# A change to a kernel

A Trainium2 kernel in raw Bass. Each change is traced through the code before it is run; then its result is given, and at the end why.

## The inputs

From the reference program:

~~~python
D_MODEL = 1024
BATCH = 1
SEQ = 256
DEPTH = 2
HEAD_DIM = 64
HEADS_PER_GROUP = 8
DILATION_GROUPS = ((128, 1), (512, 4), (2048, 16))
N_GROUPS = len(DILATION_GROUPS)
ATTN_WIDTH = N_GROUPS * HEADS_PER_GROUP * HEAD_DIM
ATTN_OUT_WIDTH = HEADS_PER_GROUP * HEAD_DIM
CONV_CH = D_MODEL
CONV_WIDTH = 31
D_FF = ((8 * D_MODEL // 3 + 255) // 256) * 256
IN_WIDTH = 3 * ATTN_WIDTH + 2 * CONV_CH + 2 * D_MODEL
ROPE_THETA = 10000.0
Q_BLOCK = 128
EPS = 1e-6
NEG = -1e30
RNN_WIDTH = 1024
RNN_BLOCKS = 16
RNN_CONV = 4
LRU_C = 8.0
NSA_HEADS = 16
NSA_KV_HEADS = 4
GQA_REP = NSA_HEADS // NSA_KV_HEADS
CMP_BLOCK = 32
CMP_STRIDE = 16
CMP_HIDDEN = 128
SLC_BLOCK = 64
SLC_TOPK = 4
WINDOW = 256
Q_CHUNK = 64
FORCE_BONUS = 1.0e4
ROPE_THETA_2 = 500000.0
ROPE_DIM = HEAD_DIM // 4
SC_WIDTH = D_MODEL
SC_CONV = 3
D_FF_2 = 2816
FFN_CONV = 3
NEG_2 = -1e30
AB_SPLITS = (RNN_WIDTH, RNN_WIDTH, NSA_HEADS * HEAD_DIM) + (NSA_KV_HEADS * HEAD_DIM,) * 6 + (3 * NSA_HEADS,)
def setup_inputs(seed=0):
    out = dict(first_inputs(seed))
    for name, value in second_inputs(seed + 1).items():
        if name != "x":
            out[name + "_2"] = value
    return out
def setup_inputs(seed=0):
    import zlib
    import numpy as np
    out = dict(_drawn_inputs(seed))
    spreads = {}
    factors = {'ffn1_norm': 2.679,
     'mix_norm': 3.199,
     'q_norm': 8.0,
     'k_norm': 8.0,
     'conv_ln_g': 2.694,
     'ffn2_norm': 3.201,
     'norm_ffn_post_2': 3.105,
     'lru_b_r_2': 8.0,
     'lru_b_i_2': 8.0,
     'cmp_pe_k_2': 45.493,
     'cmp_pe_v_2': 8.0,
     'sc_conv_b_2': 6.031,
     'ffn_conv_b_2': 3.492}
    for name, (base, spread) in spreads.items():
        noise = np.random.default_rng([zlib.crc32(name.encode()), seed]).standard_normal(out[name].shape)
        drawn = base * np.exp(spread * noise) if base else spread * noise
        out[name] = __import__('jax').numpy.asarray(drawn.astype(out[name].dtype))
    for name, factor in factors.items():
        out[name] = (out[name] * factor).astype(out[name].dtype)
    return out
~~~

## The kernel

This version passes the check below. Parts that the changes do not touch are left out, as marked.

~~~python
import math
from contextlib import ExitStack
import numpy as np
import concourse.bass as bass
from concourse import mybir
ALU = mybir.AluOpType
ACT = mybir.ActivationFunctionType
F32 = mybir.dt.float32
F32R = mybir.dt.float32r
X_AXIS = mybir.AxisListType.X
P = 128
D_MODEL = 1024
SEQ = 256
DEPTH = 2
KT = D_MODEL // P
TT = SEQ // P
D_FF = 2816
FT = D_FF // P
HD = 64
GROUPS = 3
GH = 8
GT = GH * HD // P
QT = GROUPS * GT
CONV_TAPS = 31
CONV_PAD = CONV_TAPS // 2
EPS = 1e-6
NEG = -1e30
NSA_HEADS = 16
NSA_KV = 4
NSA_REP = NSA_HEADS // NSA_KV
NSA_TILES = NSA_HEADS * HD // P
RNN_TAPS = 4
SHORT_TAPS = 3
CMP_BLOCK = 32
CMP_STRIDE = 16
N_CMP = (SEQ - CMP_BLOCK) // CMP_STRIDE + 1
HALF_BLOCK = CMP_STRIDE // 2
CMP_ROOM = 32
SCALE = 1.0 / math.sqrt(HD)
MOD_PARTS = 6
RAW = 6
MOD_BUF = 3
SPLIT = 3
TILE = KT * P
TAPS_GLU, TAPS_QK, TAPS_V, TAPS_HEADS = 8, 6, 6, 6
UNIT_GATES = 12
class Count:
    def __init__(self):
        self.count, self.now, self.per, self.before = {}, None, {}, {}
    def next(self, sem, k=1):
        self.count[sem.name] = n = self.count.get(sem.name, 0) + k
        return n if self.now is None else self.now * self.per[sem.name] + n
    def last(self, sem):
        return self.count[sem.name]
    def skip(self, sem, k):
        self.count[sem.name] = self.count.get(sem.name, 0) + k
    def turn(self, i, per):
        self.now, self.per = i, {sem.name: k for sem, k in per}
        self.before = {name: self.count.get(name, 0) for name in self.per}
    def turned(self, number):
        for name, k in self.per.items():
            asked = self.count.get(name, 0) - self.before[name]
            assert asked == k, (name, asked, k)
            self.count[name] = self.before[name] + k * number
        self.now = None
# ... lines 66 to 82 left out
VEC, N_VEC = vector_columns()
TABLES, N_TAB = {}, 0
# ... lines 85 to 93 left out
NORM_TAB = P + 2
def residue_order():
    return np.arange(SEQ).reshape(SEQ // 4, 2, 2).transpose(1, 0, 2).reshape(-1)
def shape_tables():
# ... lines 98 to 121 left out
    t["cos"] = np.tile(np.cos(ang).T, (4, 1))[:, order]
    t["sin"] = np.tile(np.sin(ang).T, (4, 1))[:, order]
# ... lines 124 to 127 left out
    c[:2 * half] = np.tile(np.cos(ang).T, (2, 1))
    s[:2 * half] = np.tile(np.sin(ang).T, (2, 1))
    t["cos16"], t["sin16"] = np.tile(c, (2, 1)), np.tile(s, (2, 1))
# ... lines 131 to 148 left out
def build(nc, x_in, weights, vecs_in, tables_in, bv_in, mod_in, out):
    with ExitStack() as ctx:
        def sb(name, *shape, dt=F32):
            return ctx.enter_context(nc.sbuf_tensor(name, [P, *shape], dt))
        def sem(name):
            return ctx.enter_context(nc.semaphore(name))
# ... lines 155 to 170 left out
        modv = sb("modv", DEPTH, MOD_PARTS, KT)
# ... lines 172 to 178 left out
        ARENA = 20750
# ... lines 180 to 240 left out
        bank = [ctx.enter_context(nc.psum_tensor(f"bank{i}", [P, 512], F32)) for i in range(8)]
        UP = 4
        def half(b, k):
            return bank[b][:, k * SEQ:(k + 1) * SEQ]
        def two(ap):
            return ap.rearrange("p (a b) -> p a b", a=2)
        def tab(name):
            at, width = TABLES[name]
            return tabs[:, at:at + width]
        def vec(name, l, k=0, width=1):
            at = VEC[name, l] + k
            return vecs[:, at:at + width]
        def rows(ap, n):
            return ap[:, None, :].broadcast_to([P, n, ap.shape[-1]])
        def cols(ap, n):
            return ap[:, :, None].broadcast_to([P, ap.shape[1], n])
# ... lines 257 to 273 left out
        dve_link = sem("dve_result_written")
# ... lines 275 to 281 left out
        x_ready = sem("x_tiles_updated")
        y_pair = sem("mixer_output_pair_taken")
        y_down = sem("ffn_output_bank_taken")
        gate_ready = sem("activated_gate_ready")
        gate_copied = sem("gate_tile_copied")
        gate_convolved = sem("gate_tile_convolved")
        hid_ready = sem("hidden_tile_ready")
        down_full = sem("down_bank_full")
        v_bias_full = sem("v_bias_loaded")
        high_ready = sem("high_part_ready")
        h_high = sem("normed_tile_high_part_ready")
        hm_full = sem("head_mean_in_psum")
        hm_root = sem("head_root_ready")
        head_recip = sem("head_reciprocal_root_ready")
        spread_full = sem("head_roots_spread_in_psum")
        rot_full = sem("rotated_in_psum")
        rot_free = sem("rotation_bank_free")
        qk_ready = sem("q_or_k_pair_ready")
        conv_link = sem("conv_tap_added")
        conv_ready = sem("convolution_ready")
        cmean_full = sem("conv_mean_in_psum")
        centred = sem("conv_centred")
        csq_ready = sem("conv_squares_ready")
        cvar_full = sem("conv_variance_in_psum")
        croot = sem("conv_root_ready")
        cnorm = sem("conv_normed")
        csilu = sem("conv_activated")
        sc_full = sem("scores_in_psum")
        sc_free = sem("scores_taken")
        smax = sem("score_maximum_ready")
        p_ready = sem("probabilities_ready")
        pt_full = sem("probabilities_turned_in_psum")
        pt_ready = sem("probabilities_turned_ready")
# ... lines 315 to 336 left out
        mod_col_full = sem("mod_columns_in_psum")
        mod_ready = sem("mod_vectors_ready")
# ... lines 339 to 367 left out
        N_TILES = weights.shape[0]
# ... lines 369 to 399 left out
        def _(pe):
            w = Count()
            state = {"tile": 0, "pair": 0, "mod": 0, "release": False}
            owed = [None, None]
            pe.wait_ge(x_loaded, w.next(x_loaded, 32))
            def mm(o, lhs, rhs, start=True, stop=True, sig=None, share=False):
                ins = pe.matmul(o, lhs, rhs, start=start, stop=stop, skip_group_check=share)
                if sig is not None:
                    ins.then_inc(sig, 1)
                elif state["release"]:
                    ins.then_inc(w_used, 1)
                    state["release"] = False
                return ins
# ... lines 413 to 417 left out
            def slot_done():
                assert not state["release"]
                state["release"] = True
# ... lines 421 to 440 left out
            def normed_pair(b):
# ... lines 442 to 449 left out
                for c, n in enumerate(tiles):
# ... lines 451 to 455 left out
                    slot_done()
            def column_pair(each=None, frees="pair", order=range(KT), between=None):
                b = pair_bank(frees)
                if each is h_ready:
                    normed_pair(b)
                    return
                column(half(b, 0), each, order=order)
                if between is not None:
                    between()
                column(half(b, 1), sig=pair_full, order=order)
            def mean_squares():
                for kt in range(KT):
                    pe.wait_ge(sq_ready, w.next(sq_ready))
                    mm(half(6, 0), tab("mean_all"), work[:, kt, :], kt == 0, kt == KT - 1,
                       stat_full if kt == KT - 1 else None)
            def ffn(mod=False):
                def down(j, par, last=False):
                    n = slot()
                    pe.wait_ge(hid_ready, w.next(hid_ready))
                    for m in range(KT):
                        product(half(m // 2, m % 2), n, m, hid_hi[:, par, :], hid_lo[:, par, :],
                                j == 0 and m % 2 == 0, last, down_full if last and m % 2 else None, share=True)
                    slot_done()
                column_pair(h_ready, None)
                if mod:
                    mod_tiles(2)
                column_pair(None, None)
                if mod:
                    mod_cols()
                down(0, 0)
                t0, p0 = state["tile"], state["pair"]
                with pe.Fori(0, (FT - 2) // 2) as i:
                    w.turn(i, [(s, 2) for s in lo_ready] + [(hid_ready, 2)])
                    for s in range(2):
                        column_pair(None, None)
                        down(1, (1 + s) % 2)
                w.turned((FT - 2) // 2)
                state["tile"], state["pair"] = t0 + 3 * (FT - 2), p0 + FT - 2
                down(FT - 1, (FT - 1) % 2, last=True)
            def token_product(o, tok, kt, n, at, first, last, sig=None):
                mm(o, h_hi[:, kt, tok], w_hi[:, n, at], first, False, share=True)
                mm(o, h_lo[:, kt, tok], w_hi[:, n, at], False, False, share=True)
                mm(o, h_hi[:, kt, tok], w_lo[:, n, at], False, last, sig, share=True)
            def token_pair():
                b = pair_bank()
                for c in range(2):
                    n = slot()
                    for tt in range(TT):
                        for k in range(KT // 2):
                            last = c == 1 and k == KT // 2 - 1
                            token_product(bank[b][:, tt * SEQ:(tt + 1) * SEQ], slice(tt * P, (tt + 1) * P),
                                          c * KT // 2 + k, n, slice(k * SEQ, (k + 1) * SEQ),
                                          (c, tt, k) == (0, 0, 0), last, pair_full if last and tt == TT - 1 else None)
                    slot_done()
            def branch_gates():
                b = pair_bank()
                n = slot()
                for tt in range(TT):
                    for kt in range(KT):
                        token_product(bank[b][:, tt * SEQ:tt * SEQ + 3 * NSA_HEADS], slice(tt * P, (tt + 1) * P), kt, n,
                                      slice(kt * P, kt * P + 3 * NSA_HEADS), (tt, kt) == (0, 0), kt == KT - 1,
                                      pair_full if (tt, kt) == (TT - 1, KT - 1) else None)
                slot_done()
            def turn(o, src, sig=None):
                ins = pe.transpose(o, src, tab("identity"))
                if sig is not None:
                    ins.then_inc(sig, 1)
            def first_mixer(l):
                if l == 0:
                    pe.wait_ge(tabs_loaded, w.next(tabs_loaded, 16))
                for m in range(KT):
                    column_pair(h_ready if m == 0 else None)
                    if m == 0:
                        mod_tiles(2)
                    if m == 1:
                        mod_cols()
                def qk_stats(i):
                    k = i % 2
                    pe.wait_ge(owed[k], w.next(owed[k]))
                    owed[k] = None
                    if i >= 1:
                        pe.wait_ge(rot_free, w.next(rot_free))
                    for c in range(2):
                        for qt in range(TT):
                            at = 4 * TT * (i % 2) + (c * TT + qt) * 2
                            mm(bank[2][:, at:at + 2], sq_buf[:, i % 2, c * SEQ + qt * P:c * SEQ + (qt + 1) * P],
                               tab("mean_head")[:, 0:P:HD], sig=hm_full if (c, qt) == (1, TT - 1) else None)
                    mm(bank[7][:, :], tab("rot"), z_buf[:, i % 2, :], sig=rot_full)
                def spread_roots(i):
                    pe.wait_ge(head_recip, w.next(head_recip))
                    if i >= 1:
                        pe.wait_ge(qk_ready, w.next(qk_ready))
                    for c in range(2):
                        for qt in range(TT):
                            for par in range(2):
                                at = (c * TT + qt) * 2 + par
                                mm(bank[6][par * HD:(par + 1) * HD, (c * TT + qt) * P:(c * TT + qt + 1) * P],
                                   head_roots[:, i % 2, at:at + 1].broadcast_to([P, HD]), tab("identity"),
                                   sig=spread_full if (c, qt, par) == (1, TT - 1, 1) else None)
                for i in range(QT):
                    column_pair(between=(lambda: spread_roots(i - 2)) if i >= 2 else None)
                    if i >= 1:
                        qk_stats(i - 1)
                    if i in (QT // 2, QT - 3):
                        mod_tiles(3, 3)
                mod_tiles(2, 3)
                for i in range(QT // 2):
                    token_pair()
                    if i == 0:
                        spread_roots(QT - 2)
                        qk_stats(QT - 1)
                    if i == 1:
                        spread_roots(QT - 1)
                    if i == 2:
                        mod_cols(3)
                pe.wait_ge(qk_ready, w.next(qk_ready))
                w.skip(rot_free, 1)
                def scores(u):
                    hd, qt = u // TT, u % TT
                    p0 = HD * (hd % 2)
                    if u >= 2:
                        pe.wait_ge(smax, w.next(smax))
                    for g in range(GROUPS):
                        k0, k1 = (0, SEQ) if g == 0 else (qt * P, (qt + 1) * P)
                        at = 0 if g == 0 else SEQ + (g - 1) * P
                        mm(bank[u % 2][:, at:at + k1 - k0],
                           qf[p0:p0 + HD, g * GT + hd // 2, qt * P:(qt + 1) * P],
                           kf[p0:p0 + HD, g * GT + hd // 2, k0:k1], sig=sc_full if g == GROUPS - 1 else None)
                def turns(u):
                    pe.wait_ge(p_ready, w.next(p_ready))
# ... lines 586 to 607 left out
                pe.wait_ge(smax, w.next(smax, 2))
                column_pair()
                pe.wait_ge(ytm_ready, w.next(ytm_ready))
                for qt in range(TT):
                    for b in range(GT):
                        turn(bank[2 + qt][:, b * P:(b + 1) * P], y_tm[:, qt, b * P:(b + 1) * P],
                             yt_full if (qt, b) == (TT - 1, GT - 1) else None)
                mod_tiles(2)
                column_pair()
                pe.wait_ge(conv_ready, w.next(conv_ready))
                for kt in range(KT):
                    mm(half(6, 0), tab("mean_all"), conv[:, kt, :], kt == 0, kt == KT - 1,
                       cmean_full if kt == KT - 1 else None)
                mod_tiles(2)
                pe.wait_ge(ya_ready, w.next(ya_ready))
                for i in range(KT // 2):
# ... lines 624 to 630 left out
                    if i == 1:
                        pe.wait_ge(csq_ready, w.next(csq_ready))
                        for kt in range(KT):
                            mm(half(6, 1), tab("mean_all"), work[:, kt, :], kt == 0, kt == KT - 1,
                               cvar_full if kt == KT - 1 else None)
                        mod_tiles(2)
                mod_tiles(2)
                pe.wait_ge(csplit, w.next(csplit, 2))
                column_pair(order=list(range(GT, KT)) + list(range(GT)))
                mod_cols()
                for i in range(1, KT // 2):
                    column_pair(order=list(range(GT, KT)) + list(range(GT)))
                for i in range(KT // 2):
                    column_pair(gmix_ready if i == 0 else None, res_pair)
            def mod_tiles(count, b=7):
                for _ in range(count):
                    n = state["mod"]
                    part, kt = divmod(n, KT)
                    state["mod"] += 1
                    if n == 0:
                        pe.wait_ge(c_ready, w.next(c_ready))
                    if kt == 0 and part:
                        pe.wait_ge(mod_ready, w.next(mod_ready))
                    pe.wait_ge(mod_w_full[n % MOD_BUF], w.next(mod_w_full[n % MOD_BUF], 16))
                    blocks = mod_w[:, n % MOD_BUF, :].rearrange("p (h j c) -> p j h c", h=2, j=4)
                    for j in range(4):
                        rows = slice(j * P // 4, (j + 1) * P // 4)
                        mm(bank[b][rows, 0:2 * P].rearrange("p (h c) -> p h c", h=2), c_act[:, kt, :], blocks[:, j],
                           kt == 0, kt == KT - 1, mod_w_used if j == 3 else None)
                    if kt == KT - 1:
                        pe.wait_ge(mod_w_used, n + 1)
                        pe.sem_inc(mod_row_full, 1)
            def mod_cols(b=7):
                pe.wait_ge(mod_row_taken, w.next(mod_row_taken))
                for h in range(2):
                    mm(bank[b][:, 2 * P + 4 * h:2 * P + 4 * h + 4], mod_rows[:, h * P:(h + 1) * P], tab("pick"),
                       sig=mod_col_full if h else None)
            def recurrent_nsa_mixer():
                column_pair(h_ready)
                mod_tiles(2)
                column_pair()
                mod_cols()
                column_pair()
                column_pair()
                for kind in range(2):
                    for g in range(NSA_KV):
                        mm(half(2 * kind + g // 2, g % 2), tab(f"dup{g % 2}"),
                           zk[:, kind, (g // 2) * SEQ:(g // 2 + 1) * SEQ],
                           sig=kdup_full if g == NSA_KV - 1 else None)
                column_pair()
                column_pair()
                def q_rotated(i):
                    if i >= 2:
                        pe.wait_ge(qrot_free, w.next(qrot_free))
                    mm(bank[6 + i % 2][:, :], tab("rot16"), qn[:, 2 * i:2 * i + 2, :].rearrange("p a b -> p (a b)"),
                       sig=qrot_full)
                def k_rotated(kind):
                    for g in range(NSA_KV):
                        src = zk[:, kind, (g // 2) * SEQ:(g // 2 + 1) * SEQ]
# ... lines 690 to 692 left out
                for i in range(4):
                    column_pair()
                    if i >= 2:
                        q_rotated(i - 2)
                for i in range(2):
                    column_pair()
                    q_rotated(2 + i)
                pe.wait_ge(kcs_ready, w.next(kcs_ready))
                for i in range(4):
                    column_pair()
                    if i == 1:
                        k_rotated(0)
# ... lines 705 to 745 left out
                for i in range(KT // 2):
                    column_pair(yrnn_ready if i == 0 else None)
                def q_half(src, hd, qt):
                    p0 = HD * (hd % 2)
                    return src[p0:p0 + HD, hd // 2, qt * P:(qt + 1) * P]
# ... lines 751 to 808 left out
                    for k in range(4):
                        qt, f = b // 2, (b % 2) * 4 + k
                        turn(bank[b][:, k * P:(k + 1) * P], y2t[:, qt, f * P:(f + 1) * P],
                             yfm_full if k == 3 else None)
                pe.wait_ge(yfm_ready, w.next(yfm_ready))
                for i in range(KT // 2):
                    column_pair(None, y_pair)
            def short_conv_mixer():
                for m in range(KT):
                    column_pair(h_ready if m == 0 else None)
                for i in range(KT // 2):
                    column_pair(None, vc_sum)
                for i in range(KT // 2):
                    column_pair(bgv_ready if i == 0 else None, y_pair)
            for l in range(DEPTH):
                mean_squares()
                if l:
                    mod_tiles(2)
                    mod_cols()
                    mod_tiles(6)
                ffn(l > 0)
                mod_tiles(3)
                mean_squares()
                mod_tiles(3)
                first_mixer(l)
                mod_tiles(3)
                mean_squares()
                mod_tiles(3)
                ffn(True)
                mod_tiles(3)
                mean_squares()
                mod_tiles(3)
            for l in range(DEPTH):
                mean_squares()
                if l == 0:
                    mod_tiles(2)
                    mod_cols()
                    mod_tiles(6)
                recurrent_nsa_mixer() if l == 0 else short_conv_mixer()
                mean_squares()
                mean_squares()
                ffn()
                mean_squares()
            assert state["mod"] == DEPTH * MOD_PARTS * KT
            assert state["tile"] == N_TILES, (state["tile"], N_TILES)
        @block.scalar
        def _(act):
            w = Count()
            state = {"pair": 0, "tile": 0, "split": 0}
            act_f = nc.scalar.activation
            def first_vectors():
                act_f(c_act[:, :, :], cols(vec("c", 0, 0, KT), P // 4), ACT.Silu).then_inc(c_ready, 1)
                act.wait_ge(lam_ready, w.next(lam_ready))
                act_f(tiny[:, 1, :], tiny[:, 0, :], ACT.Exp, scale=-1.0).then_inc(lam_exp, 1)
# ... lines 863 to 870 left out
            def next_pair(tiles=2, wait=True):
                state["tile"] += tiles
                high_parts(state["tile"] + 1)
                if wait:
                    act.wait_ge(pair_full, w.next(pair_full))
                else:
                    w.skip(pair_full, 1)
                b = UP + state["pair"] % 2
                state["pair"] += 1
                return b, pair_free[b - UP]
# ... lines 881 to 887 left out
            def norm(ready, shift):
                squares(x, ready)
                for kt in range(KT):
                    act.wait_ge(scaled, w.next(scaled))
                    act_f(h_hi[:, kt, :], work[:, kt, :], ACT.Identity,
                          bias=shift[:, kt:kt + 1] if shift is not None else 0.0).then_inc(h_high, 1)
                w.skip(h_ready, KT)
            def split_high(raw, ready):
                for i in range(0, KT, 2):
                    act.wait_ge(ready, w.next(ready))
                    act_f(h_hi[:, i:i + 2, :], raw[:, i:i + 2, :], ACT.Copy).then_inc(high_ready, 1)
            def ffn_steps(step):
                t0 = state["tile"]
                high_parts(t0 + 2)
                with act.Fori(0, FT // 2 - 1) as i:
                    w.turn(i, [(pair_full, 2), (gate_convolved, 2 * (step is conv_step)), (w_used, 6)]
                           + [(s, 16) for s in w_full])
                    for j in range(2):
                        step(j, t0 + 3 * j)
                        high_parts(t0 + 3 * j + 5)
                w.turned(FT // 2 - 1)
                state["split"] += 3 * (FT - 4)
                for j in range(FT - 2, FT):
                    step(j % 2, t0 + 3 * j)
                    high_parts(min(t0 + 3 * j + 5, t0 + 3 * FT + 1))
                state["tile"], state["pair"] = t0 + 3 * FT, state["pair"] + FT
            def plain_step(par, t):
                act.wait_ge(pair_full, w.next(pair_full))
                act_f(gate_a[:, par, :], half(UP + par, 0), ACT.Silu).then_inc(gate_ready, 1)
# ... lines 917 to 942 left out
                def head_root(i):
                    act.wait_ge(hm_full, w.next(hm_full))
                    act_f(head_roots[:, i % 2, :], bank[2][:, 4 * TT * (i % 2):4 * TT * (i % 2 + 1)], ACT.Sqrt,
                          bias=tab("eps")).then_inc(hm_root, 1)
# ... lines 947 to 964 left out
                def exponential(u):
                    act_f(probs[:, u % 2, :], scores_s[:, u % 2, :], ACT.Exp, bias=nmax[:, u:u + 1], scale=-1.0,
                          accum_out=rsum[:, u:u + 1]).then_inc(p_ready, 1)
# ... lines 968 to 1099 left out
            def short_conv_mixer():
                for m in range(KT):
                    b, _ = next_pair()
                    act_f(gate_a[:, m % 2, :], half(b, 0), ACT.Copy).then_inc(gate_copied, 1)
                for i in range(KT // 2):
                    next_pair(wait=i == KT // 2 - 1)
                split_high(vconv, vc_sum)
                for i in range(KT // 2):
                    next_pair(wait=False)
# ... lines 1109 to 1136 left out
        def _(dve):
# ... lines 1138 to 1140 left out
            def first_vectors():
                lam = vec("lam", 0, 0, KT)
                v.scalar_tensor_tensor(tiny[:, 0, :], lam, -1.0, lam, ALU.mult, ALU.max).then_inc(lam_ready, 1)
                v.tensor_scalar(tiny[:, 5, :], lam, -1.0, 0.0, ALU.mult, ALU.max).then_inc(dve_link, 1)
                dve.wait_ge(dve_link, w.next(dve_link))
                dve.wait_ge(lam_exp, w.next(lam_exp))
                e, s, q, r = tiny[:, 1, :], tiny[:, 2, :], tiny[:, 3, :], tiny[:, 4, :]
                v.tensor_scalar(s, e, 2.0, None, ALU.add).then_inc(dve_link, 1)
                dve.wait_ge(dve_link, w.next(dve_link))
                v.reciprocal(s, s).then_inc(dve_link, 1)
                dve.wait_ge(dve_link, w.next(dve_link))
                v.tensor_tensor(s, s, e, ALU.mult).then_inc(dve_link, 1)
                dve.wait_ge(dve_link, w.next(dve_link))
                v.tensor_tensor(q, s, s, ALU.mult).then_inc(dve_link, 1)
                dve.wait_ge(dve_link, w.next(dve_link))
                v.tensor_scalar(r, q, 1.0 / 17, None, ALU.mult).then_inc(dve_link, 1)
                dve.wait_ge(dve_link, w.next(dve_link))
                for odd in range(15, 1, -2):
                    v.scalar_tensor_tensor(r, r, 1.0 / odd, q, ALU.add, ALU.mult).then_inc(dve_link, 1)
                    dve.wait_ge(dve_link, w.next(dve_link))
                v.scalar_tensor_tensor(r, r, 1.0, s, ALU.add, ALU.mult).then_inc(dve_link, 1)
                dve.wait_ge(dve_link, w.next(dve_link))
                v.scalar_tensor_tensor(r, r, 2.0, tiny[:, 5, :], ALU.mult, ALU.add).then_inc(dve_link, 1)
                dve.wait_ge(dve_link, w.next(dve_link))
                v.tensor_scalar(decay[:, :], r, -4.0, None, ALU.mult).then_inc(decay_ready, 1)
                v.memset(fpad[:, :, 0:SHORT_TAPS - 1], 0.0).then_inc(dve_link, 1)
                dve.wait_ge(dve_link, w.next(dve_link))
            def low_parts(upto):
                while state["split"] <= min(upto, N_TILES - 1):
                    n = state["split"]
                    dve.wait_ge(hi_ready, w.next(hi_ready))
                    v.tensor_tensor(w_lo[:, n % SPLIT, :], w_raw[:, n % RAW, :],
                                    w_hi[:, n % SPLIT, :].bitcast(F32), ALU.subtract
                                    ).then_inc(lo_ready[n % SPLIT], 1)
                    state["split"] += 1
            def advance(tiles=2):
                state["tile"] += tiles
                low_parts(state["tile"] + 1)
            def next_pair(tiles=2, wait=True):
                advance(tiles)
                if wait:
                    dve.wait_ge(pair_full, w.next(pair_full))
                else:
                    w.skip(pair_full, 1)
                b = UP + state["pair"] % 2
                state["pair"] += 1
                return b, pair_free[b - UP]
            def skip_pairs(n, tiles=2):
                for _ in range(n):
                    next_pair(tiles, False)
            def h_low(kt, shift):
                dve.wait_ge(h_high, w.next(h_high))
                v.scalar_tensor_tensor(h_lo[:, kt, :], work[:, kt, :], shift, h_hi[:, kt, :].bitcast(F32),
                                       ALU.add, ALU.subtract).then_inc(h_ready, 1)
            def norm(gain, shift=None):
                dve.wait_ge(root_ready, w.next(root_ready))
                v.reciprocal(rinv[:, :], rinv[:, :]).then_inc(dve_link, 1)
                dve.wait_ge(dve_link, w.next(dve_link))
                for kt in range(KT):
                    v.scalar_tensor_tensor(work[:, kt, :], x[:, kt, :], gain[:, kt:kt + 1], rinv[:, :],
                                           ALU.mult, ALU.mult).then_inc(scaled, 1)
                for kt in range(KT):
                    h_low(kt, 0.0 if shift is None else shift[:, kt:kt + 1])
            def final_norm(l):
                gain = vec("final_norm", l, 0, KT)
                dve.wait_ge(root_ready, w.next(root_ready))
                v.reciprocal(rinv[:, :], rinv[:, :]).then_inc(dve_link, 1)
                dve.wait_ge(dve_link, w.next(dve_link))
                for kt in range(KT):
                    o = x if l == 0 else work
                    ins = v.scalar_tensor_tensor(o[:, kt, :], x[:, kt, :], gain[:, kt:kt + 1], rinv[:, :],
                                                 ALU.mult, ALU.mult)
                    if l or kt % 2:
                        ins.then_inc(scaled if l else x_ready, 1)
# ... lines 1215 to 1233 left out
            def hidden(par):
                g, b = gate_a[:, par, :], UP + par
                dve.wait_ge(gate_ready, w.next(gate_ready))
                v.tensor_tensor(hid_hi[:, par, :], g, half(b, 1), ALU.mult)
                v.tensor_tensor(g, g, half(b, 1), ALU.mult).then_inc(dve_link, 1)
                dve.wait_ge(dve_link, w.next(dve_link))
                v.tensor_tensor(hid_lo[:, par, :], g, hid_hi[:, par, :].bitcast(F32), ALU.subtract
                                ).then_inc(hid_ready, 1)
# ... lines 1242 to 1245 left out
                    src = fpad[:, par, k:k + SEQ]
                    tap = vecs[:, bass.ds(j * SHORT_TAPS + (at_w + k), 1)]
                    if k == 0:
                        ins = v.tensor_scalar(g, src, tap, vecs[:, bass.ds(j + at_b, 1)], ALU.mult, ALU.add)
                    else:
                        ins = v.scalar_tensor_tensor(g, src, tap, g, ALU.mult, ALU.add)
                    if k < SHORT_TAPS - 1:
                        ins.then_inc(dve_link, 1)
                        dve.wait_ge(dve_link, w.next(dve_link))
                ins.then_inc(gate_convolved, 1)
            def ffn_steps(l=None, mod=False):
                assert state["pair"] % 2 == 0
                t0 = state["tile"]
                links = 2 if l is None else 2 * SHORT_TAPS
                at = None if l is None else (VEC["ffn_conv_w", l], VEC["ffn_conv_b", l])
                low_parts(t0 + 2)
                if mod:
                    mod_copy()
                with dve.Fori(0, FT // 2 - 1) as i:
                    w.turn(i, [(gate_ready, 2), (dve_link, links), (hi_ready, 6), (gate_copied, 2 * (l is not None))])
                    for j in range(2):
                        if at:
                            gate_conv(j, i * 2 + j, *at)
                            low_parts(t0 + 3 * j + 3)
                        hidden(j)
                        low_parts(t0 + 3 * j + 5)
                w.turned(FT // 2 - 1)
                if mod:
                    mod_vector()
                state["split"] += 3 * (FT - 4)
                for j in range(FT - 2, FT):
                    if at:
                        gate_conv(j % 2, j, *at)
                        low_parts(t0 + 3 * j + 3)
                    hidden(j % 2)
                    low_parts(min(t0 + 3 * j + 5, t0 + 3 * FT + 1))
                state["tile"] = t0 + 3 * FT
                w.skip(pair_full, FT)
                state["pair"] += FT
                for b in range(4):
                    dve.wait_ge(down_full, w.next(down_full))
                    if l is None:
                        v.scalar_tensor_tensor(x[:, 2 * b:2 * b + 2, :], two(bank[b][:, :]), 0.5,
                                               x[:, 2 * b:2 * b + 2, :], ALU.mult, ALU.add).then_inc(x_ready, 1)
                    else:
                        v.tensor_copy(y[:, 2 * b:2 * b + 2, :], two(bank[b][:, :])).then_inc(y_down, 1)
            def depthwise(taps, src, dst, weight, bias):
                for m0 in range(0, KT, 2):
                    v.memset(tiny[:, 7, :], 0.0).then_inc(dve_link, 1)
                    dve.wait_ge(dve_link, w.next(dve_link))
                    for k in range(taps):
                        for m in (m0, m0 + 1):
                            if state["conv"] % (2 * taps) >= 2:
# ... lines 1299 to 1310 left out
            def first_mixer(l):
# ... lines 1312 to 1318 left out
                def some_taps(n):
                    for _ in range(n):
                        next(steps, None)
                for m in range(KT):
                    b, free = next_pair(wait=False)
                    dve.wait_ge(gate_ready, w.next(gate_ready))
                    tokens = upad[:, m, CONV_PAD:CONV_PAD + SEQ].rearrange("p (a h l) -> p h a l", h=2, l=2)
                    for r in range(2):
                        at = slice(r * P, (r + 1) * P)
                        ins = v.scalar_tensor_tensor(
                            tokens[:, r], half(b, 0)[:, at].rearrange("p (a l) -> p a l", l=2), vec("b_in", l, m),
                            gate_a[:, m % 2, at].rearrange("p (a l) -> p a l", l=2), ALU.add, ALU.mult)
                    ins.then_inc(free, 1)
                    if m >= 2:
                        some_taps(TAPS_GLU - TAPS_GLU // 2)
                    low_parts(state["tile"] + 2)
                    if m == 0:
                        mod_copy()
                    if m == 2:
                        mod_vector()
                    if m >= 2:
                        some_taps(TAPS_GLU // 2)
                def q_or_k(i):
                    gain, g = "q" if i < QT // 2 else "k", (2 * i % QT) // GT
                    z, t2, root = z_buf[:, i % 2, :], sq_buf[:, i % 2, :], head_roots[:, i % 2, :]
                    dve.wait_ge(hm_root, w.next(hm_root))
                    v.reciprocal(root, root).then_inc(head_recip, 1)
                    if i >= 1:
                        scale_heads(i - 1)
                    low_parts(state["tile"] + 2)
                    dve.wait_ge(rot_full, w.next(rot_full))
                    v.scalar_tensor_tensor(two(t2), two(bank[7][:, :]), vec(gain + "_gain_swapped", l, g),
                                           rows(tab("sin"), 2), ALU.mult, ALU.mult).then_inc(rot_free, 1)
                    v.scalar_tensor_tensor(two(z), two(z), vec(gain + "_gain", l, g), rows(tab("cos"), 2),
                                           ALU.mult, ALU.mult).then_inc(dve_link, 1)
                    dve.wait_ge(dve_link, w.next(dve_link))
                    v.tensor_tensor(z, z, t2, ALU.add).then_inc(dve_link, 1)
                def scale_heads(i):
                    dst, t0 = (qf if i < QT // 2 else kf), 2 * i % QT
                    dve.wait_ge(dve_link, w.next(dve_link))
                    dve.wait_ge(spread_full, w.next(spread_full))
                    v.tensor_tensor(dst[:, t0:t0 + 2, :], two(bank[6][:, :]), two(z_buf[:, i % 2, :]), ALU.mult
                                    ).then_inc(qk_ready, 1)
                w.skip(pair_full, QT)
                state["pair"] += QT
                advance()
                for i in range(QT):
                    advance()
                    q_or_k(i)
                    some_taps(TAPS_QK)
                mod_copy(3)
                dve.wait_ge(v_bias_full, w.next(v_bias_full, 16))
                for i in range(QT // 2):
                    b, free = next_pair(2 if i else 0)
                    v.tensor_tensor(vt[:, :, i * SEQ:(i + 1) * SEQ], two(bank[b][:, :]),
                                    rows(v_bias[:, i * SEQ:(i + 1) * SEQ], TT), ALU.add).then_inc(free, 1)
                    some_taps(TAPS_V - TAPS_V // 2)
                    low_parts(state["tile"] + 2)
                    some_taps(TAPS_V // 2)
                    if i == 1:
                        scale_heads(QT - 1)
                    if i == 4:
                        mod_vector(3)
                for u in range(units):
                    dve.wait_ge(sc_full, w.next(sc_full))
                    qt = u % TT
                    v.tensor_tensor_reduce(scores_s[:, u % 2, :], bank[u % 2][:, :], tab(f"mask{qt}"), -SCALE, -4.0 * NEG,
                                           ALU.add, ALU.min, nmax[:, u:u + 1]).then_inc(smax, 1)
                    if u < UNIT_GATES:
                        advance(1)
                    some_taps(TAPS_HEADS)
                w.skip(pair_full, UNIT_GATES // 2)
                state["pair"] += UNIT_GATES // 2
                next_pair(wait=False)
                dve.wait_ge(o_full, w.next(o_full, units))
                v.reciprocal(rrec[:, 0:units], rsum[:, 0:units]).then_inc(dve_link, 1)
                dve.wait_ge(dve_link, w.next(dve_link))
                for qt in range(TT):
                    share = rrec[:, 0:units].rearrange("p (h t) -> p t h", t=TT)[:, qt]
# ... lines 1398 to 1432 left out
                v.tensor_tensor(h_lo[:, 0:GT, :], work[:, 0:GT, :], h_hi[:, 0:GT, :].bitcast(F32), ALU.subtract
                                ).then_inc(csplit, 1)
                mod_copy()
                for i in range(KT // 2):
                    b, free = next_pair()
# ... lines 1438 to 1448 left out
                    if i == 0:
                        mod_vector()
                split_low(gmix, gmix_ready)
                for i in range(KT // 2):
                    b, _ = next_pair()
                    v.tensor_tensor(x[:, 2 * i:2 * i + 2, :], two(bank[b][:, :]), x[:, 2 * i:2 * i + 2, :], ALU.add
                                    ).then_inc(res_pair, 1)
            def mod_copy(b=7):
                dve.wait_ge(mod_row_full, w.next(mod_row_full))
                v.tensor_copy(mod_rows[:, :], bank[b][:, 0:2 * P]).then_inc(mod_row_taken, 1)
            def mod_vector(b=7):
                l, part = divmod(state["part"], MOD_PARTS)
                state["part"] += 1
                name = {1: "mix_pre", 2: "mix_post", 4: "ffn_pre", 5: "ffn_post"}.get(part)
                o = modv[:, l, part, :]
                dve.wait_ge(mod_col_full, w.next(mod_col_full))
                v.tensor_tensor(o, bank[b][:, 2 * P:2 * P + KT], vec("mod_b", l, part * KT, KT), ALU.add
                                ).then_inc(dve_link if name else mod_ready, 1)
                if name:
                    dve.wait_ge(dve_link, w.next(dve_link))
                    v.scalar_tensor_tensor(o, o, 1.0, vec(name, l, 0, KT), ALU.add, ALU.mult).then_inc(mod_ready, 1)
            def recurrent_nsa_mixer():
# ... lines 1471 to 1473 left out
                def xr_pair(i):
                    b, free = next_pair()
                    v.tensor_copy(xpad[:, 2 * i:2 * i + 2, RNN_TAPS - 1:], two(bank[b][:, :])).then_inc(free, 1)
                mod_copy()
                mod_vector()
                xr_pair(0)
                xr_pair(1)
# ... lines 1481 to 1645 left out
            def short_conv_mixer():
                v.memset(vpad[:, :, 0:SHORT_TAPS - 1], 0.0)
                for m in range(KT):
                    b, free = next_pair(wait=False)
                    dve.wait_ge(gate_copied, w.next(gate_copied))
                    v.tensor_tensor(vpad[:, m, SHORT_TAPS - 1:SHORT_TAPS - 1 + SEQ], gate_a[:, m % 2, :], half(b, 1),
                                    ALU.mult).then_inc(free, 1)
                steps = depthwise(SHORT_TAPS, vpad, vconv, lambda m, k: vec("sc_conv_w", 0, m * SHORT_TAPS + k),
                                  lambda m: vec("sc_conv_b", 0, m))
                next(steps)
                for i in range(KT // 2):
                    b, _ = next_pair()
                    for _ in range(2 * SHORT_TAPS):
                        next(steps, None)
                    v.tensor_tensor(vconv[:, 2 * i:2 * i + 2, :], vconv[:, 2 * i:2 * i + 2, :], two(bank[b][:, :]),
                                    ALU.mult).then_inc(vc_sum, 1)
                split_low(vconv, bgv_ready)
                for i in range(KT // 2):
                    b, _ = next_pair()
                    v.tensor_copy(y[:, 2 * i:2 * i + 2, :], two(bank[b][:, :])).then_inc(y_pair, 1)
            dve.wait_ge(x_loaded, w.next(x_loaded, 32))
            dve.wait_ge(vecs_loaded, w.next(vecs_loaded, 16))
            for l in range(DEPTH):
                norm(vec("ffn1_norm", l, 0, KT))
                if l:
                    mod_copy()
                    mod_vector()
                else:
                    low_parts(2)
                    first_vectors()
                ffn_steps(None, l > 0)
                first_mixer(l)
                norm(vec("ffn2_norm", l, 0, KT))
                ffn_steps(None, True)
                final_norm(l)
            for l in range(DEPTH):
                if l == 0:
                    mod_copy()
                    mod_vector()
                dve.wait_ge(mod_ready, w.next(mod_ready, MOD_PARTS))
                norm(modv[:, l, 1, :], modv[:, l, 0, :])
                if l == 0:
                    recurrent_nsa_mixer()
                else:
                    short_conv_mixer()
                add_normed(modv[:, l, 2, :], x_ready)
                norm(modv[:, l, 4, :], modv[:, l, 3, :])
                ffn_steps(l)
                add_normed(modv[:, l, 5, :], x_ready if l < DEPTH - 1 else out_ready)
def block_tiles(w):
    k, n = w.shape
    return w.reshape(KT, P, n // P, P).transpose(2, 1, 0, 3).reshape(n // P, P, TILE)
def token_tiles(w):
    k, n = w.shape
    return w.reshape(2, KT // 2, P, n // SEQ, SEQ).transpose(3, 0, 2, 1, 4).reshape(2 * n // SEQ, P, TILE)
def weight_tiles(a):
    lots = []
    def add(t):
        lots.append(t.reshape(-1, P, TILE))
    def ffn(gate, up, down):
        g, u = block_tiles(gate), block_tiles(up)
        d = down.reshape(FT, P, TILE)
        add(g[0]), add(u[0])
        for j in range(1, FT):
            add(g[j]), add(u[j]), add(d[j - 1])
        add(d[FT - 1])
# ... lines 1712 to 1765 left out
    def put(name, l, value):
        t[:, VEC[name, l]:VEC[name, l] + value.shape[1]] = value
    def columns(v):
        return v.reshape(-1, P).T
    def taps(w):
        k = w.shape[0]
        return w.reshape(k, -1, P).transpose(2, 1, 0).reshape(P, -1)
# ... lines 1773 to 1804 left out
def kernel(**inputs):
# ... lines 1806 to 1820 left out
    args = [nc.dram_tensor(name, value.shape, F32, kind="ExternalInput").ap() for name, value in arrays.items()]
    out = nc.dram_tensor("out_fm", (P, KT, SEQ), F32, kind="ExternalOutput").ap()
# ... lines 1823 to 1826 left out
~~~

## The check

Each version is built for the chip and then run in the instruction-level simulator with its race detector on. The run must end, and the outputs must be finite and agree with the reference within bounds. A version can fail by a data race, a semaphore race, a deadlock, NaN or inf, wrong values, a read of memory that it has not written, or a refusal by the build. The simulator fills memory that was never written with NaN and refuses most reads of bytes that still belong to an earlier tile. The race detector takes semaphore waits and drains, with what follows from them, as order. Queue order serves between TensorE's matmuls and transposes, except in the row-tile case below; on another engine it does not order a compute instruction's write after an earlier compute instruction's read, whatever the distance. It also counts as data races, when nothing orders them, two engines on one PSUM bank and 32-partition quadrant, reads included; two matmuls from different row tiles of one tiling mode into one bank and quadrant; and two Pool instructions in which different Q7 cores both read or both write the same 16 partitions, the cores being counted from each operand's start partition. A wait on an engine's compute instruction covers its earlier compute instructions. Most reads of SBUF or PSUM bytes last written under another tensor's name are refused, padding included.

## Change 1, to the kernel above

~~~diff
--- before.py
+++ after.py
@@ -295,6 +295,7 @@
         head_recip = sem("head_reciprocal_root_ready")
         spread_full = sem("head_roots_spread_in_psum")
         rot_full = sem("rotated_in_psum")
+        z_turned = sem("rotary_sum_ready")
         rot_free = sem("rotation_bank_free")
         qk_ready = sem("q_or_k_pair_ready")
         conv_link = sem("conv_tap_added")
@@ -481,7 +482,7 @@
                     mod_tiles(2)
                 column_pair(None, None)
                 if mod:
-                    mod_cols()
+                    mod_tiles(2)
                 down(0, 0)
                 t0, p0 = state["tile"], state["pair"]
                 with pe.Fori(0, (FT - 2) // 2) as i:
@@ -491,6 +492,8 @@
                         down(1, (1 + s) % 2)
                 w.turned((FT - 2) // 2)
                 state["tile"], state["pair"] = t0 + 3 * (FT - 2), p0 + FT - 2
+                if mod:
+                    mod_cols()
                 down(FT - 1, (FT - 1) % 2, last=True)
             def token_product(o, tok, kt, n, at, first, last, sig=None):
                 mm(o, h_hi[:, kt, tok], w_hi[:, n, at], first, False, share=True)
@@ -525,9 +528,9 @@
                     pe.wait_ge(tabs_loaded, w.next(tabs_loaded, 16))
                 for m in range(KT):
                     column_pair(h_ready if m == 0 else None)
-                    if m == 0:
-                        mod_tiles(2)
-                    if m == 1:
+                    if m < 4:
+                        mod_tiles(1)
+                    if m == 5:
                         mod_cols()
                 def qk_stats(i):
                     k = i % 2
@@ -556,8 +559,10 @@
                     column_pair(between=(lambda: spread_roots(i - 2)) if i >= 2 else None)
                     if i >= 1:
                         qk_stats(i - 1)
-                    if i in (QT // 2, QT - 3):
-                        mod_tiles(3, 3)
+                    if i < KT:
+                        mod_tiles(1, 3)
+                    if i == KT + 1:
+                        mod_cols(3)
                 mod_tiles(2, 3)
                 for i in range(QT // 2):
                     token_pair()
@@ -566,7 +571,9 @@
                         qk_stats(QT - 1)
                     if i == 1:
                         spread_roots(QT - 1)
-                    if i == 2:
+                    if i < 5:
+                        mod_tiles(2 if i == 0 else 1, 3)
+                    else:
                         mod_cols(3)
                 pe.wait_ge(qk_ready, w.next(qk_ready))
                 w.skip(rot_free, 1)
@@ -669,8 +676,9 @@
                 column_pair(h_ready)
                 mod_tiles(2)
                 column_pair()
+                mod_tiles(2)
+                column_pair()
                 mod_cols()
-                column_pair()
                 column_pair()
                 for kind in range(2):
                     for g in range(NSA_KV):
@@ -822,28 +830,20 @@
                     column_pair(bgv_ready if i == 0 else None, y_pair)
             for l in range(DEPTH):
                 mean_squares()
-                if l:
-                    mod_tiles(2)
-                    mod_cols()
-                    mod_tiles(6)
                 ffn(l > 0)
-                mod_tiles(3)
+                mod_tiles(2)
                 mean_squares()
-                mod_tiles(3)
+                mod_tiles(2)
                 first_mixer(l)
-                mod_tiles(3)
+                mod_tiles(2)
                 mean_squares()
-                mod_tiles(3)
+                mod_tiles(2)
                 ffn(True)
-                mod_tiles(3)
+                mod_tiles(2)
                 mean_squares()
-                mod_tiles(3)
+                mod_tiles(2)
             for l in range(DEPTH):
                 mean_squares()
-                if l == 0:
-                    mod_tiles(2)
-                    mod_cols()
-                    mod_tiles(6)
                 recurrent_nsa_mixer() if l == 0 else short_conv_mixer()
                 mean_squares()
                 mean_squares()
@@ -1259,8 +1259,6 @@
                 links = 2 if l is None else 2 * SHORT_TAPS
                 at = None if l is None else (VEC["ffn_conv_w", l], VEC["ffn_conv_b", l])
                 low_parts(t0 + 2)
-                if mod:
-                    mod_copy()
                 with dve.Fori(0, FT // 2 - 1) as i:
                     w.turn(i, [(gate_ready, 2), (dve_link, links), (hi_ready, 6), (gate_copied, 2 * (l is not None))])
                     for j in range(2):
@@ -1271,7 +1269,7 @@
                         low_parts(t0 + 3 * j + 5)
                 w.turned(FT // 2 - 1)
                 if mod:
-                    mod_vector()
+                    mod_copy()
                 state["split"] += 3 * (FT - 4)
                 for j in range(FT - 2, FT):
                     if at:
@@ -1279,6 +1277,8 @@
                         low_parts(t0 + 3 * j + 3)
                     hidden(j % 2)
                     low_parts(min(t0 + 3 * j + 5, t0 + 3 * FT + 1))
+                if mod:
+                    mod_vector()
                 state["tile"] = t0 + 3 * FT
                 w.skip(pair_full, FT)
                 state["pair"] += FT
@@ -1332,9 +1332,9 @@
                     if m >= 2:
                         some_taps(TAPS_GLU - TAPS_GLU // 2)
                     low_parts(state["tile"] + 2)
-                    if m == 0:
+                    if m == 4:
                         mod_copy()
-                    if m == 2:
+                    if m == 6:
                         mod_vector()
                     if m >= 2:
                         some_taps(TAPS_GLU // 2)
@@ -1352,10 +1352,10 @@
                     v.scalar_tensor_tensor(two(z), two(z), vec(gain + "_gain", l, g), rows(tab("cos"), 2),
                                            ALU.mult, ALU.mult).then_inc(dve_link, 1)
                     dve.wait_ge(dve_link, w.next(dve_link))
-                    v.tensor_tensor(z, z, t2, ALU.add).then_inc(dve_link, 1)
+                    v.tensor_tensor(z, z, t2, ALU.add).then_inc(z_turned, 1)
                 def scale_heads(i):
                     dst, t0 = (qf if i < QT // 2 else kf), 2 * i % QT
-                    dve.wait_ge(dve_link, w.next(dve_link))
+                    dve.wait_ge(z_turned, w.next(z_turned))
                     dve.wait_ge(spread_full, w.next(spread_full))
                     v.tensor_tensor(dst[:, t0:t0 + 2, :], two(bank[6][:, :]), two(z_buf[:, i % 2, :]), ALU.mult
                                     ).then_inc(qk_ready, 1)
@@ -1366,7 +1366,10 @@
                     advance()
                     q_or_k(i)
                     some_taps(TAPS_QK)
-                mod_copy(3)
+                    if i == KT - 1:
+                        mod_copy(3)
+                    if i == KT + 1:
+                        mod_vector(3)
                 dve.wait_ge(v_bias_full, w.next(v_bias_full, 16))
                 for i in range(QT // 2):
                     b, free = next_pair(2 if i else 0)
@@ -1378,7 +1381,8 @@
                     if i == 1:
                         scale_heads(QT - 1)
                     if i == 4:
-                        mod_vector(3)
+                        mod_copy(3)
+                mod_vector(3)
                 for u in range(units):
                     dve.wait_ge(sc_full, w.next(sc_full))
                     qt = u % TT
@@ -1667,10 +1671,7 @@
             dve.wait_ge(vecs_loaded, w.next(vecs_loaded, 16))
             for l in range(DEPTH):
                 norm(vec("ffn1_norm", l, 0, KT))
-                if l:
-                    mod_copy()
-                    mod_vector()
-                else:
+                if l == 0:
                     low_parts(2)
                     first_vectors()
                 ffn_steps(None, l > 0)
@@ -1679,9 +1680,6 @@
                 ffn_steps(None, True)
                 final_norm(l)
             for l in range(DEPTH):
-                if l == 0:
-                    mod_copy()
-                    mod_vector()
                 dve.wait_ge(mod_ready, w.next(mod_ready, MOD_PARTS))
                 norm(modv[:, l, 1, :], modv[:, l, 0, :])
                 if l == 0:
~~~

### Trace

1. Hunks in diff order.
 - New semaphore `z_turned`.
 - PE `ffn(mod)`: second pair followed by `mod_tiles(2)` (bank 7); `mod_cols()` moved after the Fori, before the last `down`.
 - PE `first_mixer`: one bank-7 tile for m=0..3, cols at m=5; one bank-3 tile for i=0..7, cols(3) at i=9; token phase 2,1,1,1,1 tiles, cols(3) at i=5.
 - PE `recurrent_nsa_mixer`: 2+2 tiles, cols after the third pair.
 - PE main: counts of 3 become 2; two blocks removed.
 - DVE `ffn_steps`: copy after the loop, vector after step 21.
 - DVE `first_mixer`: copy m=4, vector m=6; `z_turned` replaces `dve_link` in q_or_k/scale_heads; copy(3) i=7, vector(3) i=9; copy(3) at token 4, vector(3) after the loop.
 - DVE main: the matching copy/vector pairs removed.

2. Tile counts.
 - l=0: 2+2+4=8 (part 0); 8 in q/k (1); 2+6=8 (2); the four printed `mod_tiles(2)` late in the mixer (3).
 - Then 2+2+ffn 4 (4); 2+2+ffn(True) of l=1 4 (5).
 - l=1 mixer: parts 6 to 9. ffn: part 10. 2+2+recurrent 4: part 11.
 - Total 96 = DEPTH*MOD_PARTS*KT, so the assert holds. The old counts also give 96 from printed lines, so no hidden calls are implied.
 - DVE calls: 4+1+1+4+1+1=12 copies and 12 vectors, in the same order, with banks 7,3,3,7 matching PE.

3. Part 0 in `first_mixer`.
 - Could m=5 cols deadlock? PE's eighth tile is at m=3, so `mod_row_full` is raised. DVE at m=4 first runs `low_parts(state["tile"] + 2)`: relative tile 12, which needs tile 9 released.
 - The release rides on the next unsignalled matmul, the first of column pair m=5, ahead of `mod_cols`. The copy then raises `mod_row_taken`.
 - DVE m=5 needs tile 11 released. That rides on the h=0 matmul of `mod_cols`, which is unsignalled and whose wait is already met.
 - The vector at m=6 waits on cols from m=5. No cycle.

4. Bank 7 against the rotation.
 - `qk_stats(0)` writes `bank[7]` at PE i=1. Could DVE still be reading it in `mod_vector`? At i=0 `mod_tiles(1, 3)` begins part 1 and executes `pe.wait_ge(mod_ready, ...)`, value 1 (7 for l=1), raised by that vector. Ordered.

5. Bank 3 during q/k.
 - The last of eight tiles comes at i=7. DVE `q_or_k(7)` needs `qk_stats(7)` from PE i=8, then copies. PE cols come at i=9, after `qk_stats(8)`.
 - DVE vector follows `q_or_k(9)`, which needs PE i=10, past the cols.
 - DVE `q_or_k(8)` splits up to relative tile 22 and needs tile 19, released by the first unsignalled matmul of `qk_stats(8)`, before the cols.
 - After i=11, `mod_tiles(2,3)` waits for `mod_ready` of part 1; DVE reaches it without anything later from PE. Stats use bank 2, roots bank 6, rotation bank 7, so nothing else enters bank 3.

6. `z_turned`.
 - With `dve_link`, would a vector at i=9 disturb an outstanding increment? Now z's add raises `z_turned` to i+1 and `scale_heads(i)` waits for i+1; `scale_heads(11)` waits for 12 (24 in l=1).
 - The i=9 `mod_vector` sees a `dve_link` with every earlier increment already waited for; the taps generator's printed memset also waits at once.
 - The add still reads t2 and z after the `dve_link` wait, whose increment follows t2's writer on the same engine. `qk_ready` still follows the `z_turned` wait, so anyone ordered by `qk_ready` stays ordered. Sound.

7. Token phase.
 - Tiles: 2 before, 2 at i=0, 1 at i=1..4, making 8. DVE i=4 `low_parts` needs relative tile 9 released; the first matmul of `mod_tiles(1,3)` carries it. Copy(3) follows.
 - PE i=5 cols(3) carries the release of tile 11, which DVE i=5 needs, and its own wait was met at DVE i=4.
 - Vector(3) now comes after the loop. Could head matmuls hit bank 3 first? Printed `scores` uses banks u%2. `turns` waits for `p_ready`, raised by the exponentials over DVE's scores, and the first `smax` comes after the vector in DVE order. A wait on an engine's compute instruction covers its earlier compute instructions. The rest of heads and turns is hidden; no bank-3 write before `turns` is printed.

8. `ffn(True)`.
 - PE loop, first trip: pairs 2,3 and downs 1,2. Last trip: pairs 20,21 and downs 19,20. DVE loop: steps 0..19, then `mod_copy`, then 20 and 21.
 - Does PE need the copy earlier? Down 20 needs hidden 20, after a copy whose eight rows were complete before down 0. PE cols then meet their wait.
 - The release of tile 64 rides on the h=0 matmul, so DVE's final `low_parts(t0+67)` can pass. DVE's vector follows and the next part waits on `mod_ready`.
 - `w.turn` does not list the mod semaphores, and none is used inside the loop. `mod_vector`'s `dve_link` use is outside it as well. `down` banks are 0..3, pairs 4 and 5, statistics 6; bank 7 is undisturbed.

9. Single buffers.
 - `mod_rows` is overwritten by the next `mod_copy` only after the preceding `mod_vector` waited for `mod_col_full`, raised by the last reader of those rows. `modv` slices are distinct per part. `pick` is covered by the `tabs_loaded` wait at the start of `first_mixer(0)`; the first cols come later.

10. Recurrent mixer, the riskiest place.
 - PE: pair 0, tiles, pair 1, tiles, pair 2, cols, pair 3. DVE prints `mod_copy`, `mod_vector`, `xr_pair(0)`. If `xr_pair(0)` consumed pair 0, pair 2 would wait for a free bank that sits behind the vector: a deadlock.
 - Three DVE lines are hidden. The kdup matmuls read `zk` with no wait of their own after pair 3. The bank-free waits of pairs 2 and 3 can order them, which suggests that pairs 0 and 1 hold `zk` and are freed before. `xr_pair(0)` is then pair 2.
 - Passing over two pairs advances tiles by 4 and splits up to t0+5, exactly what pair 2 (tiles 4 and 5) needs; tile 5's slot needs tile 2, used in pair 1. The copy needs only tiles before pair 2.
 - `q_rotated(1)` into bank 7 is behind frees given after the vector. Closed on this inference.

11. Final waits.
 - DVE's `mod_ready` wait is 6 for l=0, with 11 parts done, and 12 for l=1, with part 11 done in the recurrent mixer. DVE's reads of `modv` in `norm` and `add_normed` come after these. PE's last wait is 11.
 - The mod weight loader is hidden; `mod_w_full` use per tile is unchanged in order, and whether it shares a queue with the weights is not printed.

12. Weighing. No printed line shows a race, a lost increment or a cycle. The riskiest new order is pair 2 before `mod_cols` in the recurrent mixer, closed by the kdup argument together with tile 5 being split. The expected outcome is a pass, with a residual chance of deadlock in hidden parts.

Verdict before the run: it passes the check (chance of passing: 87 in 100).

### Result

The version passed the check. It also gave the right result on a Trainium2 chip.

## Why change 1 passed

A near version failed with a data race:

~~~text
RaceCondition: Single-core race (core 0)
READ(modv) without proper synchronization with prior op WRITE(modv) which is DVE instruction #410, but this READ is only synchronized with DVE instructions through #407.
Prior Instruction I-14491 : DVE TensorTensor wait:S[mod_columns_in_psum]>=2 out=[dt.float32@modv_set+8:[[96, 128], [1, 8]]] in=[dt.float32@bank3_set+256:[[512, 128], [1, 8]], dt.float32@vecs_set+388:[[1424, 128], [1, 8]]] op=AluOpType.add  update:S[dve_result_written]++1
[cut]
~~~

From that version to this one (the hunks that bear on the fault; 5 others are left out):

~~~diff
--- before.py
+++ after.py
@@ -296,4 +296,5 @@
         spread_full = sem("head_roots_spread_in_psum")
         rot_full = sem("rotated_in_psum")
+        z_turned = sem("rotary_sum_ready")
         rot_free = sem("rotation_bank_free")
         qk_ready = sem("q_or_k_pair_ready")
@@ -1352,8 +1353,8 @@
                                            ALU.mult, ALU.mult).then_inc(dve_link, 1)
                     dve.wait_ge(dve_link, w.next(dve_link))
-                    v.tensor_tensor(z, z, t2, ALU.add).then_inc(dve_link, 1)
+                    v.tensor_tensor(z, z, t2, ALU.add).then_inc(z_turned, 1)
                 def scale_heads(i):
                     dst, t0 = (qf if i < QT // 2 else kf), 2 * i % QT
-                    dve.wait_ge(dve_link, w.next(dve_link))
+                    dve.wait_ge(z_turned, w.next(z_turned))
                     dve.wait_ge(spread_full, w.next(spread_full))
                     v.tensor_tensor(dst[:, t0:t0 + 2, :], two(bank[6][:, :]), two(z_buf[:, i % 2, :]), ALU.mult
~~~

The place that breaks easily is `mod_vector(3)`, now called at i == KT + 1 = 9, between `q_or_k(9)` and `scale_heads(9)`, which runs inside `q_or_k(10)`.

In the near version the last add of `q_or_k(9)` raised `dve_link`, and its wait was deferred to `scale_heads(9)`. Call the count already waited for N. That add makes the semaphore N+1. The first add of `mod_vector` makes it N+2, but its `w.next(dve_link)` asks only for N+1, which the rotary add supplies. The following `scalar_tensor_tensor(o, o, 1.0, ...)` may then read `modv` early.

The message names this write: a DVE TensorTensor from `bank3_set+256` to `modv_set+8` (layer 0, part 1), waiting for `mod_columns_in_psum` >= 2 and raising `dve_result_written`. The read was ordered only through #407, while the write is #410.

Here the add ends in `.then_inc(z_turned, 1)` and `scale_heads` waits on `z_turned`. `dve_link` therefore has nothing outstanding, and the wait for N+1 means `mod_vector`'s own add. In the kernel before the change, `mod_vector(3)` ran at token i == 4, after `scale_heads(QT - 1)` at i == 1 had taken the last deferred count.

The deciding rule is that a Vector read after write needs a wait that covers the write, or an explicit drain.

The trace in hindsight. Step 6 decided it: it asked whether the vector at i=9 would meet an outstanding increment, and closed that with `z_turned`. It did not spell out the N+1 against N+2 slip that the near version shows.

The recount gives 96 tiles and 12 copies, and the mixer banks 7, 3, 3, 7.

Step 10 rested on three left-out DVE lines and an inference from `zk`; step 7 left the hidden part of `turns` open, and step 11 the weight loader. The pass settles that none of these deadlocks or races in the simulator. The correct chip run shows that the kernel also ends with the right result there.

To carry over. When a block that raises and waits on a shared counting semaphore is moved, check whether another increment of that semaphore is still unclaimed at the new place, because the block's wait will then be met by the older increment. Giving the deferred wait its own semaphore, as `z_turned` does, removes that case.
